# A change to a kernel

A Trainium2 kernel in raw Bass. Each change is traced through the code before it is run; then its result is given, and at the end why.

## The inputs

From the reference program:

~~~python
D_MODEL = 1024
BATCH = 1
SEQ = 256
DEPTH = 1
PLE_DIM = 256
D_CONF = D_MODEL // 2
D_SC = D_MODEL // 2
N_GROUPS_CONF = 8
N_GROUPS_SC = 8
CONF_KERNEL = 31
SC_KERNEL = 3
FFN_KERNEL = 3
D_FF = 2816
EPS = 1e-6
W_IN_COLS = 2 * D_CONF + 3 * D_SC + 2 * D_MODEL
HEAD_DIM = 64
SWA_Q_HEADS = 8
SWA_KV_HEADS = 2
SWA_GROUP = SWA_Q_HEADS // SWA_KV_HEADS
WINDOW = 128
DIFF_HEADS = 4
DIFF_V_DIM = 2 * HEAD_DIM
SWA_WIDTH = SWA_Q_HEADS * HEAD_DIM
DIFF_WIDTH = DIFF_HEADS * DIFF_V_DIM
MIX_WIDTH = SWA_WIDTH + DIFF_WIDTH
QA_COLS = SWA_Q_HEADS * HEAD_DIM
KA_COLS = SWA_KV_HEADS * HEAD_DIM
VA_COLS = SWA_KV_HEADS * HEAD_DIM
QB_COLS = DIFF_HEADS * 2 * HEAD_DIM
KB_COLS = DIFF_HEADS * 2 * HEAD_DIM
VB_COLS = DIFF_HEADS * DIFF_V_DIM
IN_COLS = QA_COLS + KA_COLS + VA_COLS + QB_COLS + KB_COLS + VB_COLS
Q_BLOCK = 128
D_FF_2 = 4 * D_MODEL
CONV_WIDTH = 3
_drawn_inputs = setup_inputs
def setup_inputs(seed=0):
    out = dict(first_inputs(seed))
    for name, value in second_inputs(seed + 1).items():
        if name != "x":
            out[name + "_2"] = value
    return out
def setup_inputs(seed=0):
    import zlib
    import numpy as np
    out = dict(_drawn_inputs(seed))
    spreads = {}
    factors = {'b_gate': 8.0,
     'ln_a_b': 4.768,
     'conv_f_b': 4.076,
     'g_ple': 5.335,
     'diff_lq1_2': 6.161,
     'diff_lk1_2': 5.218,
     'conv_b_2': 3.421,
     'diff_lq2_2': 64.0,
     'diff_lk2_2': 64.0}
    for name, (base, spread) in spreads.items():
        noise = np.random.default_rng([zlib.crc32(name.encode()), seed]).standard_normal(out[name].shape)
        drawn = base * np.exp(spread * noise) if base else spread * noise
        out[name] = __import__('jax').numpy.asarray(drawn.astype(out[name].dtype))
    for name, factor in factors.items():
        out[name] = (out[name] * factor).astype(out[name].dtype)
    return out
~~~

## The kernel

This version passes the check below. Parts that the changes do not touch are left out, as marked.

~~~python
import math
from contextlib import ExitStack
import numpy as np
import concourse.bass as bass
from concourse import mybir
P = 128
TOK = 256
D = 1024
DC = D // P
D_CONF = D_SC = 512
CK = D_CONF // P
TAPS_A, TAPS_B, TAPS_F = 31, 3, 3
# ... lines 13 to 17 left out
HD = 64
EPS = 1e-6
SWA_HEADS, DIFF_HEADS = 8, 4
LAMBDA_INIT = 0.8 - 0.6 * math.exp(-0.3 * 0)
# ... lines 22 to 59 left out
LATE_STEP = 16
OUT2_BEGUN = 4
OUT2_SIDE = (4, 5)
def make_steps():
    steps = [dict(unit=u if u < len(IN2_TILES) else None, copies=[], v_trans=None, pair=None,
                  score=None, trans=None, pv=None, y_sum=None, y_scale=None, y_chunks=[], out2=None)
# ... lines 66 to 75 left out
    for i in range(5):
        at = (7 if i == 0 else 7 + 2 * i) + 5
        steps[at]["y_sum"], steps[at + 1]["y_scale"] = i, i
        steps[at + 2]["y_chunks"] = [0, 1] if i == 0 else [3 + i]
        if i == 0:
            steps[at + 3]["y_chunks"] = [2, 3]
    there = 0
    for n, step in enumerate(steps):
        if 0 <= n - len(IN2_TILES) < OUT2_BEGUN:
            step["out2"] = (n - len(IN2_TILES), there)
        there += len(step["y_chunks"])
# ... lines 87 to 90 left out
for _step in STEPS:
    _tiles = [IN2_TILES[_step["unit"]]] if _step["unit"] is not None else []
    _y_tiles = [("y", _c) for _c in _step["y_chunks"][:1] if _c < LATE_Y]
    _v_tiles = [("v_T", _step["v_trans"])] if _step["v_trans"] is not None else []
# ... lines 95 to 98 left out
CHUNK0 = {}
_n = 0
for _name, _chunks in [("h_in", DC), ("s", CK), ("a", CK), ("mix", DC), ("f", FC), ("y", DC), ("f2", FC2)]:
    CHUNK0[_name] = _n
# ... lines 103 to 112 left out
ALL_ADDED = ("up", "gate")
SQ, ADD = {}, {}
for _name in NORMS:
    for _c in range(CK if _name == "ln" else DC):
        for _key in [("final", _c), ("final_g", _c)] if _name == "final" else [(_name, _c)]:
            SQ[_key] = len(SQ) + 1
            if _name != "up2" and 0 < _c < (CK if _name == "ln" else DC) - (_name not in ALL_ADDED):
                ADD[_key] = len(ADD) + 1
SQ_SRC0 = {"up": 0, "gate": DC, "final": 2 * DC, "up2": 3 * DC}
SCALES = {"in": 1, "up": 2, "gate": 3, "final": 4, "up2": 5}
SCALED0 = {"in": 0, "up": IN_DEFERRED, "gate": IN_DEFERRED + 2 * FC,
           "up2": IN_DEFERRED + 2 * FC + DC}
# ... lines 125 to 130 stand in the diff
assert sum(CONV_STEPS[:LN_MEAN]) >= 2 * TAPS_A
def on_pool(u):
    if UNIT0["in2"] <= u < UNIT0["up2"] + LEAD:
        return False
    if u < UNIT0["b_out"]:
        return 4 <= u and (u % 2 == 1 or u % RING == 0 and u > IN_DEFERRED)
    if u < UNIT0["up"]:
        return u % 2 == 1 and u not in (UNIT0["ple"] + 1, UNIT0["ple"] + 3)
    if UNIT0["gate"] + LEAD <= u < UNIT0["in2"] or u == UNIT0["down"] + LEAD:
        return False
    return u % RING == 3 and u != UNIT0["up"] + LEAD
VEC_COLS = [("g_mix", DC), ("b_gate", 2 * DC), ("conv_a_w", CK * TAPS_A), ("conv_a_b", CK),
            ("ln_a_g", CK), ("ln_a_b", CK), ("conv_b_w", CK * TAPS_B), ("g_ffn", DC),
            ("conv_f_w", FC * TAPS_F), ("conv_f_b", FC), ("g_ple", DC), ("g_final", DC),
            ("attn_pre_g_2", DC), ("swa_out_g_2", 4), ("diff_subln_g_2", 1), ("attn_post_g_2", DC),
# ... lines 146 to 165 left out
def tile_release():
    r = {}
    for i in range(CK):
        r[2 * i], r[2 * i + 1] = ("pad_ready", i + 1), ("sig_ready", i + 1)
        r[8 + 3 * i], r[9 + 3 * i] = ("sig_ready", CK + i + 1), ("sconv_step", 3 * i + 3)
        r[10 + 3 * i] = ("op_lo", CHUNK0["s"] + i + 1)
        r[TILE0["b_out"] + i] = ("mix_step", i + 1)
        r[TILE0["ple"] + i] = ("branch_ready", i + 1)
        r[TILE0["a_out"] + i] = ("op_lo", CHUNK0["mix"] + 2 * i + 2)
    for n in range(2 * DC):
        r[20 + n] = ("gates_ready", n + 1)
    for c in range(DC):
        r[TILE0["o"] + c] = ("sq_src", SQ_SRC0["up"] + c + 1)
        r[TILE0["down"] + c] = ("sq_src", SQ_SRC0["gate"] + c + 1)
        r[TILE0["gate"] + c] = ("sq_src", SQ_SRC0["final"] + c + 1)
        r[TILE0["out2"] + c] = ("branch_ready", 4 + c + 1)
    for j in range(FC):
        r[TILE0["up"] + 2 * j] = ("taps_done", 2 * j + 2)
        r[TILE0["up"] + 2 * j + 1] = ("src_ready", CHUNK0["f"] + j + 1)
# ... lines 185 to 191 stand in the diff
def build(nc, d):
    f32, f32r = mybir.dt.float32, mybir.dt.float32r
    ALU, ACT, AX = mybir.AluOpType, mybir.ActivationFunctionType, mybir.AxisListType
    ds = bass.ds
    with ExitStack() as ctx:
        sem = lambda name: ctx.enter_context(nc.semaphore(name))
        at = [(nc.sbuf_base + 31) // 32 * 32]
        def aligned(offset, size):
            step = 64 if size >= 1024 else 32
            return (offset + step - 1) // step * step
        def sb(name, shape, dt=f32, offset=None, past=0):
            size = 4 * math.prod(shape[1:])
            if offset is not None:
                return nc.alloc_sbuf_tensor_at(name, shape, dt, offset=offset)
            at[0] = aligned(at[0] - past, size) + past
            t = nc.alloc_sbuf_tensor_at(name, shape, dt, offset=at[0])
            at[0] += size
# ... lines 209 to 215 stand in the diff
        lexp = sb("lexp", [P, 2])
        neg_lam = sb("neg_lam", [P, 1])
        sinks = sb("sinks", [P, SWA_HEADS])
        mean_sq = sb("mean_sq", [P, 4])
        inv_ms = sb("inv_ms", [P, 2])
        rstd_in2 = sb("rstd_in2", [P, 2])
        rstd, post_rstd = sb("rstd", [P, 4]), sb("post_rstd", [P, 2])
        minus_half = sb("minus_half", [P, 8])
        o_ss = sb("o_ss", [P, 2, 2])
        o_ms, o_rstd = sb("o_ms", [P, 2]), sb("o_rstd", [P, 2])
        zeros, unused = ones_over[:, P + 1:P + 2], ones_over[:, P + 2:P + 3]
# ... lines 227 to 243 left out
        src = [sb(f"src{i}", [P, TOK]) for i in range(2)]
# ... lines 245 to 288 left out
        y_a, y_b = place("y_a", [P, 2, 512]), place("y_b", [P, 2, 512])
        y_hi, y_lo = place("y_hi", [P, DC, TOK], f32r), place("y_lo", [P, DC, TOK], f32r)
# ... lines 291 to 293 left out
        y_ss = place("y_ss", [P, 5, 2])
        y_ms, y_rstd = place("y_ms", [P, 5, 2]), place("y_rstd", [P, 5, 2])
        bank = [ctx.enter_context(nc.psum_tensor(f"bank{i}", [P, 512], f32)) for i in range(8)]
        stat, rbc = bank[4], bank[5]
        a_pad = [bank[6], bank[7], bank[4], bank[5]]
        a_value = [pad[:, TAPS_A - 1:TAPS_A - 1 + TOK] for pad in a_pad]
        late_y = [bank[6], bank[7]]
        score_ps, probT_ps, pv_ps = [bank[6], bank[7]], bank[4], bank[5]
        def y_tile(c):
            if c >= LATE_Y:
                return late_y[(c - LATE_Y) % 2][:, 0:TOK]
            half = c % 2 if c < 4 else 0
# ... lines 306 to 311 stand in the diff
            return bank[UP2_BANKS[0]][:, TOK:] if name == "up2" else stat
        def rbc_of(name):
            return bank[UP2_BANKS[1]][:, TOK:] if name == "up2" else rbc
        def ff_tile(name, n, turn):
            if name == "up2":
                return bank[UP2_BANKS[RING * (turn % 2) + n]][:, 0:TOK]
            return bank[slot(TILE0[name] + n)][:, 0:TOK]
        def in_tile(u):
            if u < IN_DEFERRED:
                return a_value[IN_VALUES.index(u)] if u in IN_VALUES else bank[IN_BANKS[u]][:, 0:TOK]
            return bank[slot(u)][:, 0:TOK]
        def s_tile(i):
# ... lines 324 to 344 left out
        src_ready = sem("src_ready")
        first_in, first_hi, first_lo = sem("first_in"), sem("first_hi"), sem("first_lo")
        op_hi, op_lo = sem("op_hi"), sem("op_lo")
# ... lines 348 to 361 left out
        gg_ready = sem("gg_ready")
# ... lines 363 to 397 left out
        y_ms_done, y_rstd_done, y_norm = sem("y_ms_done"), sem("y_rstd_done"), sem("y_norm")
        yT_done = sem("yT_done")
# ... lines 400 to 421 left out
        def _(sp):
            def load(name, i, wait, col=0):
                s, n = wait
                if n is not None:
# ... lines 426 to 481 left out
        def _(pool):
            nc.gpsimd.memset(minus_half[:], -0.5).then_inc(pool_const, 1)
            pool.wait_ge(pool_const, 1)
            def rest_of_unit(u, it=0, blocks=None):
                if u < N_UNITS and on_pool(u):
# ... lines 487 to 489 left out
                    nc.gpsimd.tensor_tensor(w_lo[s][:, cols], raw[s][:, cols],
                                            w_hi[s][:, cols].bitcast(f32), ALU.subtract
# ... lines 492 to 517 left out
            for u in range(1, UNIT0["b_out"] - 1):
# ... lines 519 to 521 left out
                if u in (24, 26):
                    c = u // 2 - 12
                    pool.wait_ge(p_hi_ready, c + 1)
                    nc.gpsimd.tensor_tensor(p_lo[:, c, :], p_raw[:, c, :],
                                            p_hi[:, c, :].bitcast(f32), ALU.subtract
# ... lines 527 to 567 left out
            nc.gpsimd.tensor_tensor(rstd_in2[:], rstd[:, 0:2], rstd[:, 2:4], ALU.mult
                                    ).then_inc(rstd_ready, 1)
            for n, step in enumerate(STEPS):
                if step["y_scale"] is not None:
                    i = step["y_scale"]
                    pool.wait_ge(y_ms_done, i + 1)
                    nc.gpsimd.tensor_tensor(y_rstd[:, i, :], y_ms[:, i, :], minus_half[:, 0:2],
                                            ALU.pow).then_inc(y_rstd_done, 1)
                if 0 < n <= len(IN2_TILES):
                    rest_of_unit(UNIT0["in2"] + n + LEAD)
                if 3 <= n < 3 + DC:
# ... lines 579 to 583 left out
                    nc.gpsimd.tensor_scalar(X[:, c, :], X[:, c, :], vcol("g_final", c), None,
                                            ALU.mult).then_inc(x_final, 1)
                    pool.wait_ge(x_final, 2 * c + 1)
                    nc.gpsimd.tensor_tensor(X[:, c, :], X[:, c, :], scales[:, 1, :], ALU.mult
# ... lines 588 to 618 left out
        def _(act):
            def round_unit(u, it=0, blocks=None):
# ... lines 621 to 627 left out
                nc.scalar.activation(hi_of(u)[:, cols], raw[s][:, cols], ACT.Copy).then_inc(hi_ready, 1)
# ... lines 629 to 631 left out
            def square(name, c, source, scale=1.0):
# ... lines 633 to 648 left out
                nc.scalar.activation(to, source, ACT.Square, scale=scale).then_inc(sq_ready, 1)
            def gained(name, c, gain):
                nc.scalar.activation((h2_hi if name in ("in", "in2") else h_hi)[:, c, :],
                                     X[:, c, :], ACT.Copy, scale=gain).then_inc(h_hi_ready, 1)
# ... lines 653 to 656 left out
            def keep_scales(name, parts=1):
                act.wait_ge(rbc_ready, NORM[name] + 1)
                nc.scalar.activation(scales[:, 0:parts, :].rearrange("p s t -> p (s t)"),
                                     rbc_of(name)[:, 0:parts * TOK], ACT.Copy).then_inc(scales_ready, 1)
            def round_chunk(n, hi):
                act.wait_ge(src_ready, n + 1)
                nc.scalar.activation(hi, src[n % 2][:], ACT.Copy).then_inc(op_hi, 1)
# ... lines 664 to 670 left out
            for c in range(DC):
                act.wait_ge(x_in[c // 2], 16)
                gained("in", c, g_first[:, c:c + 1])
                if c == 1:
                    act.wait_ge(first_in, 16)
                    nc.scalar.activation(w_hi[0][:, first_half(0)], raw[0][:, first_half(0)], ACT.Copy
                                         ).then_inc(first_hi, 1)
                if c == 3:
                    act.wait_ge(raw_in[0], 16)
                    nc.scalar.activation(w_hi[0][:, first_half(1)], raw[0][:, first_half(1)], ACT.Copy
# ... lines 681 to 693 left out
            def round_in(c):
                round_chunk(CHUNK0["h_in"] + c, h_hi[:, c, :])
# ... lines 696 to 712 left out
            def round_s(i):
                act.wait_ge(src_ready, CHUNK0["s"] + i + 1)
                nc.scalar.activation(s_hi[:, i, :], s_tile(i), ACT.Copy).then_inc(op_hi, 1)
            act.wait_ge(p_in, 16)
            for c in range(2):
                nc.scalar.activation(p_hi[:, c, :], p_raw[:, c, :], ACT.Copy
                                     ).then_inc(p_hi_ready, 1)
            for i in range(CK):
                for r in range(3):
# ... lines 722 to 725 left out
                    if r == 0:
                        act.wait_ge(unit_done, u + 1)
                        act.wait_ge(pad_ready, i + 1)
                        nc.scalar.activation(ev[i][:], in_tile(u), ACT.Copy
                                             ).then_inc(sig_ready, 1)
            act.wait_ge(vec_in, 16)
            for n in range(2 * DC):
# ... lines 733 to 742 left out
                nc.scalar.activation(g[:, c, :], in_tile(u), ACT.Sigmoid,
                                     bias=vcol("b_gate", b)).then_inc(gates_ready, 1)
            def keep_embedding(i):
                act.wait_ge(unit_done, UNIT0["ple"] + i + 1)
                nc.scalar.activation(branch[:, 2 * i:2 * i + 2, :].rearrange("p c t -> p (c t)"),
                                     bank[slot(TILE0["ple"] + i)][:], ACT.Copy
                                     ).then_inc(branch_ready, 1)
            def silu_sigmoid(c):
                act.wait_ge(ln_step, CK + c + 1)
                nc.scalar.activation(ev[c][:], conv[:, c, :], ACT.Sigmoid,
                                     bias=vcol("ln_a_b", c), scale=vcol("ln_a_g", c)
                                     ).then_inc(silu_ready, 1)
            def round_a(c):
                round_chunk(CHUNK0["a"] + c, a_hi[:, c, :])
# ... lines 757 to 765 left out
            round_a(2)
            ahead(UNIT0["b_out"] + 3)
            round_a(3)
            for i in range(4):
                ahead(UNIT0["ple"] + i)
                keep_embedding(i)
            for i in range(4):
                ahead(UNIT0["a_out"] + i)
                act.wait_ge(src_ready, CHUNK0["mix"] + 2 * i + 2)
                nc.scalar.activation(h2_hi[:, 2 * i:2 * i + 2, :].rearrange("p c t -> p (c t)"),
                                     bank[slot(TILE0["a_out"] + i)][:], ACT.Copy).then_inc(op_hi, 2)
            for c in range(DC):
# ... lines 778 to 784 stand in the diff
                nc.scalar.activation(ev[q][:], cg[q][:], ACT.Gelu_apprx_tanh).then_inc(gelu_ready, 1)
            def keep_x(b):
                act.wait_ge(xT_done, b + 1)
                for half in range(2):
                    nc.scalar.activation(X_tok[:, b, o_cols(half)], xT_ps[b][half][:], ACT.Copy
                                         ).then_inc(xT_kept, 1)
            def keep_branch_tok(b, half):
                act.wait_ge(branchT_done, b + 1)
                nc.scalar.activation(branch_tok[:, b, o_cols(half)], branch_ps[b][half][:], ACT.Copy,
                                     scale=post_rstd[:, b:b + 1]).then_inc(branchT_kept, 1)
            def feed_forward(name, it, value_conv, w, b, first=False, last_blocks=None, turn=0):
                base, n0 = UNIT0[name], FF_CHUNK0[name]
                per_pair = 2 if value_conv else 1
                for n in range(RING):
# ... lines 799 to 817 left out
                    if r == 0 or value_conv:
                        act.wait_ge(scaled, RING * it + (SCALED0[name] + n + 1))
                        col = per_pair * j + r
                        nc.scalar.activation((cg if r == 0 else cv)[q][:],
                                             ff_tile(name, n, turn), ACT.Identity,
                                             bias=vcol(b, col), scale=vcol(w, 3 * col + 2)
                                             ).then_inc(tap_ready, 1)
                    if r == 1 and not (first and q == 0):
                        round_hidden(n0, j - 1, 1 - q)
# ... lines 827 to 831 left out
            for n in range(DC):
# ... lines 833 to 835 left out
                if n == 0:
                    round_hidden(CHUNK0["f"], FC - 1, 1)
                ahead(UNIT0["down"] + 2 * n + 1)
                if n > 0:
                    gained_and_squared("gate", "gate", n - 1, vcol("g_ple", n - 1))
            gained_and_squared("gate", "gate", DC - 1, vcol("g_ple", DC - 1))
            def final_chunk(c):
                gained_and_squared("final", "in2", c, gg[:, c:c + 1])
                square("final_g", c, X[:, c, :], vcol("g_final", c))
            act.wait_ge(gg_ready, 1)
# ... lines 846 to 862 left out
            def copy_v(i):
# ... lines 864 to 866 left out
                nc.scalar.activation(to, bank[slot(IN2_TILE["v_T", i])][:, 0:TOK].rearrange(
                    "p (b n) -> p b n", b=2), ACT.Copy).then_inc(v_ready, 1)
# ... lines 869 to 873 left out
                                         accum_out=row_sum[:, m, b:b + 1]).then_inc(exp_done, 1)
            def copy_prob_T(m):
                act.wait_ge(trans_done, m + 1)
                if m >= 2:
                    act.wait_ge(pv_done, m - 1)
                nc.scalar.activation(prob_T[m % 2][:], probT_ps[:, 0:3 * P], ACT.Copy
                                     ).then_inc(probT_done, 1)
            def y_squares(i):
                act.wait_ge(y_done, 2 * (8 if i == 0 else 8 + 2 * i))
                for b in range(2):
                    part = y_a[:, b, :] if i == 0 else y_b[:, b, P * (i - 1):P * i]
                    if 2 * i + b:
# ... lines 886 to 894 stand in the diff
                    keep_scales("final", 2)
                    act.wait_ge(lam_step, 2)
                    nc.scalar.activation(lexp[:], lsum[:], ACT.Exp).then_inc(lam_exp, 1)
                if step["v_trans"] is not None:
                    copy_v(step["v_trans"])
                if step["trans"] is not None:
# ... lines 901 to 910 stand in the diff
                    ahead(UNIT0["in2"] + n)
            def keep_branch(name, norm, c, unit, gain):
                act.wait_ge(unit_done, unit + 1)
                source = out2_tile(c)
                square(norm, c, source)
                nc.scalar.activation(branch[:, c, :], source, ACT.Copy, scale=vcol(gain, c)
                                     ).then_inc(branch_ready, 1)
            for c in range(DC):
                u = UNIT0["out2"] + c
                if c > len(OUT2_SIDE):
                    ahead(u)
                if c == OUT2_BEGUN:
# ... lines 923 to 926 left out
            for c in range(DC):
                gained_and_squared("up2", "up2", c, vcol("ffn_pre_g_2", c))
# ... lines 929 to 935 left out
            def o_squares(half, b):
# ... lines 937 to 942 left out
                nc.scalar.activation(o_sq[:], o_tile(half, b)[:], ACT.Square, scale=D ** -0.5,
                                     accum_out=o_ss[:, b, half:half + 1]).then_inc(o_ss_done, 1)
            for r in range(32):
# ... lines 946 to 948 left out
                if r == 1:
                    round_hidden(CHUNK0["f2"], FC2 - 1, 1)
# ... lines 951 to 955 left out
        def _(dve):
            def rest_of_unit(u, it=0, blocks=None):
# ... lines 958 to 962 left out
                nc.vector.tensor_tensor(lo_of(u)[:, cols], raw[s][:, cols],
                                        hi_of(u)[:, cols].bitcast(f32), ALU.subtract
# ... lines 965 to 968 left out
            def gained_rest(name, c, gain):
                hi, lo = (h2_hi, h2_lo) if name in ("in", "in2") else (h_hi, h_lo)
                dve.wait_ge(h_hi_ready, DEFERRED0[name] + c + 1)
                nc.vector.scalar_tensor_tensor(lo[:, c, :], X[:, c, :], gain,
                                               hi[:, c, :].bitcast(f32), ALU.mult, ALU.subtract
# ... lines 974 to 982 left out
            def mean_square(name):
# ... lines 984 to 993 left out
                nc.vector.tensor_tensor(mean_sq[:, 2:4], stat[:, 2:4], inv_ms[:], ALU.mult
# ... lines 995 to 998 left out
            def scale_in(u):
# ... lines 1000 to 1002 left out
                nc.vector.tensor_tensor(in_tile(u), in_tile(u), scales[:, 0, :], ALU.mult
                                        ).then_inc(scaled, 1)
            def scale_tile(name, n, t, u, it=0, turn=0):
# ... lines 1006 to 1009 left out
                nc.vector.tensor_tensor(tile, tile, scales[:, 0, :], ALU.mult).then_inc(scaled, 1)
            def src_free(n):
                if n >= 2:
                    dve.wait_ge(op_lo, n - 1)
            def rest_of_chunk(n, hi, lo):
                dve.wait_ge(op_hi, n + 1)
                nc.vector.tensor_tensor(lo, src[n % 2][:], hi.bitcast(f32), ALU.subtract
                                        ).then_inc(op_lo, 1)
# ... lines 1018 to 1023 left out
            def rest_of_first(half, here, done):
                dve.wait_ge(*here)
                nc.vector.tensor_tensor(w_lo[0][:, first_half(half)], raw[0][:, first_half(half)],
                                        w_hi[0][:, first_half(half)].bitcast(f32), ALU.subtract
# ... lines 1028 to 1043 left out
            def conv_steps(first, last):
                for n in range(first, min(last, 2 * TAPS_A)):
                    pair, k = divmod(n, TAPS_A)
                    tap = TAPS_A - 1 if k == 0 else k - 1
                    for r in range(2):
                        i = 2 * pair + r
                        w = vcol("conv_a_w", i * TAPS_A + tap)
                        if k == 0:
                            dve.wait_ge(pad_ready, i + 1)
                            nc.vector.tensor_scalar(conv[:, i, :], a_pad[i][:, tap:tap + TOK],
                                                    w, vcol("conv_a_b", i), ALU.mult, ALU.add
                                                    ).then_inc(conv_step, 1)
                        else:
                            dve.wait_ge(conv_step, 2 * n + r - 1)
                            nc.vector.scalar_tensor_tensor(conv[:, i, :], a_pad[i][:, tap:tap + TOK],
                                                           w, conv[:, i, :], ALU.mult, ALU.add
# ... lines 1060 to 1067 left out
            def in_sources(first):
                for c in (first, first + 1):
                    n = CHUNK0["h_in"] + c
                    src_free(n)
                    nc.vector.scalar_tensor_tensor(src[n % 2][:], X[:, c, :], g_first[:, c:c + 1],
                                                   rbc[:, 0:TOK], ALU.mult, ALU.mult
                                                   ).then_inc(src_ready, 1)
            def in_rests(first):
                for c in (first, first + 1):
                    rest_of_chunk(CHUNK0["h_in"] + c, h_hi[:, c, :], h_lo[:, c, :])
            def pad_a(i):
                dve.wait_ge(sig_ready, i + 1)
                nc.vector.tensor_tensor(a_value[i], in_tile(2 * i), ev[i][:], ALU.mult
# ... lines 1081 to 1096 left out
            dve.wait_ge(src_ready, CHUNK0["h_in"] + DC)
# ... lines 1098 to 1106 left out
            def rest_s(i):
                dve.wait_ge(op_hi, CHUNK0["s"] + i + 1)
                nc.vector.tensor_tensor(s_lo[:, i, :], s_tile(i), s_hi[:, i, :].bitcast(f32),
                                        ALU.subtract).then_inc(op_lo, 1)
            for i in range(CK):
                for r in range(3):
                    u = 8 + 3 * i + r
                    ahead(u)
                    if r == 1:
                        dve.wait_ge(sig_ready, CK + i + 1)
                        dve.wait_ge(unit_done, u + 1)
                        nc.vector.tensor_tensor(cv_pad[:, i, TAPS_B - 1:], in_tile(u),
                                                ev[i][:], ALU.mult).then_inc(pad_ready, 1)
                    if r == 2:
                        dve.wait_ge(sconv_step, 3 * i + 3)
                        dve.wait_ge(unit_done, u + 1)
                        nc.vector.tensor_tensor(s_tile(i), s_tile(i), sconv[:, i % 2, :], ALU.mult
                                                ).then_inc(src_ready, 1)
# ... lines 1125 to 1127 left out
                    if r == 1:
                        sc = in_tile(u)
                        dve.wait_ge(pad_ready, CK + i + 1)
                        nc.vector.tensor_scalar(sc, cv_pad[:, i, 2:2 + TOK],
                                                vcol("conv_b_w", 3 * i + 2), None, ALU.mult
                                                ).then_inc(sconv_step, 1)
                        for tap in (0, 1):
                            dve.wait_ge(sconv_step, 3 * i + 1 + tap)
                            nc.vector.scalar_tensor_tensor(sc if tap == 0 else sconv[:, i % 2, :],
                                                           cv_pad[:, i, tap:tap + TOK],
                                                           vcol("conv_b_w", 3 * i + tap), sc,
                                                           ALU.mult, ALU.add).then_inc(sconv_step, 1)
# ... lines 1140 to 1144 left out
            def gate_branch(i):
                dve.wait_ge(unit_done, UNIT0["b_out"] + i + 1)
                dve.wait_ge(gates_ready, DC)
                nc.vector.tensor_tensor(mix[:, 2 * i:2 * i + 2, :],
                                        bank[slot(TILE0["b_out"] + i)][:],
                                        gate_b[:, 2 * i:2 * i + 2, :], ALU.mult
                                        ).then_inc(mix_step, 1)
            dve.wait_ge(mean_ready, 1)
            for c in range(CK):
                nc.vector.tensor_tensor(conv[:, c, :], conv[:, c, :], rbc[:, 0:TOK],
                                        ALU.subtract).then_inc(ln_step, 1)
# ... lines 1156 to 1161 left out
            def scale_chunk(c):
                nc.vector.tensor_tensor(conv[:, c, :], conv[:, c, :], rbc[:, 0:TOK], ALU.mult
                                        ).then_inc(ln_step, 1)
            def affine(c):
                dve.wait_ge(ln_step, CK + c + 1)
                nc.vector.tensor_scalar(tmp[c][:], conv[:, c, :], vcol("ln_a_g", c),
                                        vcol("ln_a_b", c), ALU.mult, ALU.add).then_inc(affine_done, 1)
            def silu_chunk(c):
                n = CHUNK0["a"] + c
                dve.wait_ge(silu_ready, c + 1)
                dve.wait_ge(affine_done, c + 1)
                src_free(n)
                nc.vector.tensor_tensor(src[n % 2][:], tmp[c][:], ev[c][:], ALU.mult
                                        ).then_inc(src_ready, 1)
            def rest_a(c):
                rest_of_chunk(CHUNK0["a"] + c, a_hi[:, c, :], a_lo[:, c, :])
# ... lines 1178 to 1187 left out
            affine(2)
            scale_chunk(3)
            silu_chunk(2)
            rest_a(1)
            affine(3)
            silu_chunk(3)
            rest_a(2)
            ahead(UNIT0["b_out"] + 3)
            rest_a(3)
            gate_branch(3)
            for i in range(4):
                ahead(UNIT0["ple"] + i)
# ... lines 1200 to 1205 stand in the diff
            dve.wait_ge(lam_step, 1)
            nc.vector.reduce_sum(lsum[:], lprod[:], axis=AX.X).then_inc(lam_step, 1)
            def pair_of(tile, i):
                return tile[:, 2 * i:2 * i + 2, :].rearrange("p c t -> p (c t)")
            def gated(i):
                dve.wait_ge(unit_done, UNIT0["a_out"] + i + 1)
                dve.wait_ge(gates_ready, 2 * DC)
                tile = bank[slot(TILE0["a_out"] + i)][:]
                nc.vector.tensor_tensor(tile, tile, pair_of(gate_a, i), ALU.mult).then_inc(mix_step, 1)
            def mixed(i):
                dve.wait_ge(mix_step, 4 + i + 1)
                tile = bank[slot(TILE0["a_out"] + i)][:]
                nc.vector.tensor_tensor(tile, tile, pair_of(mix, i), ALU.add).then_inc(src_ready, 2)
            def rest_mixed(i):
                dve.wait_ge(op_hi, CHUNK0["mix"] + 2 * i + 2)
                nc.vector.tensor_tensor(pair_of(h2_lo, i), bank[slot(TILE0["a_out"] + i)][:],
                                        pair_of(h2_hi, i).bitcast(f32), ALU.subtract
                                        ).then_inc(op_lo, 2)
# ... lines 1224 to 1231 left out
            def add_to_x(name, c, source, wait):
                dve.wait_ge(*wait)
                nc.vector.tensor_tensor(X[:, c, :], source, X[:, c, :], ALU.add
                                        ).then_inc(sq_src, 1)
            for c in range(DC):
# ... lines 1237 to 1240 left out
                if c > 0:
                    gained_rest("up", c - 1, vcol("g_ffn", c - 1))
            gained_rest("up", DC - 1, vcol("g_ffn", DC - 1))
            ahead(UNIT0["o"] + DC - 1)
            def rest_of_hidden(n0, j, q):
                dve.wait_ge(op_hi, j + (n0 + 1))
                nc.vector.tensor_tensor(f_lo[:, ds(j, 1), :], src[q][:],
                                        f_hi[:, ds(j, 1), :].bitcast(f32), ALU.subtract
                                        ).then_inc(op_lo, 1)
            def tap(name, k, tile, c, source, col, w):
# ... lines 1251 to 1254 left out
                nc.vector.scalar_tensor_tensor(c[:, k:TOK], source[:, 0:TOK - k],
                                               vcol(w, 3 * col + (2 - k)), c[:, k:TOK],
                                               ALU.mult, ALU.add).then_inc(taps_done, 1)
            def value_tap(name, k, j, q, w, turn):
                tap(name, k, 2 * j + 1, cv[q], ff_tile(name, 2 * q + 1, turn), 2 * j + 1, w)
            def multiply(name, j, q, value_conv):
# ... lines 1261 to 1267 left out
                dve.wait_ge(op_lo, j + (FF_CHUNK0[name] - 1))
                nc.vector.tensor_tensor(src[q][:], value, ev[q][:], ALU.mult
                                        ).then_inc(src_ready, 1)
            def feed_forward(name, it, value_conv, w, first=False, last_blocks=None, turn=0):
                base, t0, n0 = UNIT0[name], TILE0[name], FF_CHUNK0[name]
                per_pair = 2 if value_conv else 1
                for n in range(RING):
# ... lines 1275 to 1286 left out
                    if r == 0:
                        if begun and value_conv:
                            value_tap(name, 1, j - 1, 1 - q, w, turn_before)
                        if not first:
                            rest_of_hidden(n0, j - 2, q)
# ... lines 1292 to 1306 left out
            for c in range(DC):
                u = UNIT0["down"] + 2 * c
                if c == 0:
                    rest_of_hidden(CHUNK0["f"], FC - 2, 0)
                    multiply("up", FC - 1, 1, False)
                ahead(u)
                if c == 0:
                    rest_of_hidden(CHUNK0["f"], FC - 1, 1)
                ahead(u + 1)
                add_to_x("gate", c, bank[slot(TILE0["down"] + c)][:, 0:TOK], (unit_done, u + 2))
                if c > 0:
                    gained_rest("gate", c - 1, vcol("g_ple", c - 1))
            gained_rest("gate", DC - 1, vcol("g_ple", DC - 1))
            for c in range(DC + 1):
# ... lines 1321 to 1326 left out
                if c > 0:
                    tile = bank[slot(TILE0["gate"] + c - 1)][:, 0:TOK]
                    dve.wait_ge(pg_ready, c)
                    nc.vector.tensor_tensor(tile, tile, branch[:, c - 1, :], ALU.mult
                                            ).then_inc(res_step, 1)
                    add_to_x("final", c - 1, tile, (res_step, c))
                if c > 1:
                    gained_rest("in2", c - 2, gg[:, c - 2:c - 1])
                if 1 < c < DC - 1:
                    ahead(UNIT0["gate"] + c)
            gained_rest("in2", DC - 1, gg[:, DC - 1:DC])
            ahead(UNIT0["gate"] + DC - 1)
            def copy_out(tile, unit):
                kind, i = tile
                source = bank[slot(IN2_TILE[tile])]
                dve.wait_ge(unit_done, UNIT0["in2"] + unit + 1)
                dve.wait_ge(scales_ready, SCALES["final"])
                scale = HD ** -0.5 if kind[0] == "q" else 1.0
# ... lines 1345 to 1349 left out
                nc.vector.scalar_tensor_tensor(to, source[:, 0:TOK], scale, scales[:, 0, :],
                                               ALU.mult, ALU.mult).then_inc(copied, 1)
            def biased_max(m):
# ... lines 1353 to 1360 left out
                nc.vector.scalar_tensor_tensor(
# ... lines 1362 to 1364 left out
                    ALU.mult, ALU.add).then_inc(bias_done, 1)
# ... lines 1366 to 1369 left out
            def denominators(m):
# ... lines 1371 to 1377 left out
                nc.vector.tensor_scalar(rden[:, m, :], rden[:, m, :], neg_lam[:, 0:1], None,
                                        ALU.mult).then_inc(den_done, 1)
            def scaled_output(m):
# ... lines 1381 to 1383 left out
                for b in range(2):
                    if kind == "swa":
                        nc.vector.tensor_scalar(y_a[:, b, HD * h:HD * (h + 1)],
                                                pv_ps[:, HD * b:HD * (b + 1)],
                                                rden[:, m, b:b + 1], None, ALU.mult
                                                ).then_inc(y_done, 1)
                    else:
                        y, pv = y_b[:, b, P * h:P * (h + 1)], pv_ps[:, P * b:P * (b + 1)]
                        if part == 0:
                            nc.vector.tensor_scalar(y, pv, rden[:, m, b:b + 1], None, ALU.mult
                                                    ).then_inc(y_done, 1)
                        else:
                            dve.wait_ge(y_done, 2 * m)
                            nc.vector.scalar_tensor_tensor(y, pv, rden[:, m, b:b + 1], y, ALU.mult,
                                                           ALU.add).then_inc(y_done, 1)
            def y_mean_square(i):
# ... lines 1400 to 1423 stand in the diff
                if n == 0:
                    mean_square("final")
                if n < 3:
                    ahead(UNIT0["in2"] + n)
                if n == 4:
                    dve.wait_ge(lam_exp, 1)
                    nc.vector.scalar_tensor_tensor(neg_lam[:], lexp[:, 1:2], LAMBDA_INIT,
                                                   lexp[:, 0:1], ALU.subtract, ALU.subtract
# ... lines 1432 to 1458 stand in the diff
                    ahead(UNIT0["in2"] + n - 1)
            def scale_branch(c):
                nc.vector.tensor_tensor(tmp[c % 4][:], branch[:, c, :], rbc[:, 0:TOK], ALU.mult
                                        ).then_inc(res_step, 1)
            for c in range(1 + len(OUT2_SIDE), DC):
                ahead(UNIT0["out2"] + c)
            mean_square("post")
            dve.wait_ge(branch_ready, 4 + DC)
            dve.wait_ge(rbc_ready, NORM["post"] + 1)
            for c in range(DC):
                if c >= 4:
                    dve.wait_ge(sq_src, SQ_SRC0["up2"] + c - 3)
# ... lines 1471 to 1476 left out
                if c > 1:
                    gained_rest("up2", c - 2, vcol("ffn_pre_g_2", c - 2))
            for c in (DC - 2, DC - 1):
                gained_rest("up2", c, vcol("ffn_pre_g_2", c))
# ... lines 1481 to 1491 left out
            def with_gain(half, b):
                dve.wait_ge(o_ss_done, 2 * half + b + 1)
                nc.vector.tensor_tensor(o_gain[:, b, o_cols(half)], o_tile(half, b)[:],
                                        post_gain[:, o_cols(half)], ALU.mult).then_inc(o_gained, 1)
# ... lines 1496 to 1499 left out
            def add_result(b, half):
                dve.wait_ge(o_gained, 2 * half + b + 1)
                nc.vector.scalar_tensor_tensor(X_tok[:, b, o_cols(half)], o_gain[:, b, o_cols(half)],
                                               o_rstd[:, b:b + 1], X_tok[:, b, o_cols(half)],
                                               ALU.mult, ALU.add).then_inc(out_ready, 1)
# ... lines 1505 to 1510 left out
            for r in range(32):
                if r == 0:
                    value_tap("up2", 1, FC2 - 1, 1, "conv_w_2", 1)
                    rest_of_hidden(CHUNK0["f2"], FC2 - 2, 0)
# ... lines 1515 to 1519 left out
                if r == 2:
                    rest_of_hidden(CHUNK0["f2"], FC2 - 1, 1)
# ... lines 1522 to 1538 left out
        sems = dict(pad_ready=pad_ready, sig_ready=sig_ready, src_ready=src_ready,
                    mix_step=mix_step, branch_ready=branch_ready, gates_ready=gates_ready,
                    ms_ready=ms_ready, sq_src=sq_src, pg_ready=pg_ready, taps_done=taps_done, copied=copied,
                    v_ready=v_ready, sconv_step=sconv_step, op_lo=op_lo)
        @block.tensor
        def _(pe):
# ... lines 1545 to 1550 left out
            def products(ps, s, block0, ks, hi, lo, start, stop, ready=None, w=None):
                w_of = w or (w_hi[s], w_lo[s])
                for n, k in enumerate(ks):
                    if ready is not None:
# ... lines 1555 to 1562 left out
            def lagging(tiles, ks, hi, lo, hi_here, lo_here, start, stop):
                for k in list(ks) + [None]:
                    if k is not None:
# ... lines 1566 to 1570 left out
                    if k != ks[0]:
                        behind = ks[-1] if k is None else k - 1
                        pe.wait_ge(*lo_here(behind))
                        for ps, s in tiles:
                            last = nc.tensor.matmul(ps, w_hi[s][:, behind * P:(behind + 1) * P],
                                                    lo[:, behind, :], start=False,
                                                    stop=stop and k is None)
                            if stop and k is None:
                                last.then_inc(unit_done, 1)
            def chunk_rounded(name):
                return lambda k: (op_hi, CHUNK0[name] + k + 1)
            def deferred_rounded(name):
                return lambda k: (h_hi_ready, DEFERRED0[name] + k + 1)
            def chunk_ready(name):
                return lambda k: (op_lo, CHUNK0[name] + k + 1)
            def deferred_ready(name):
                return lambda k: (h_lo_ready, DEFERRED0[name] + k + 1)
            def mean_squares(name):
# ... lines 1589 to 1600 left out
                for n in range(len(parts)):
                    for b in range(2):
                        for k, part in enumerate(sums):
                            if part is last_sq and b == 0:
# ... lines 1605 to 1803 left out
            def transposes(m):
                pe.wait_ge(exp_done, 2 * (m + 1))
                source = pieces(m)
                if m >= 1:
                    pe.wait_ge(probT_done, m)
                for n in range(3):
                    last = nc.tensor.transpose(probT_ps[:, n * P:(n + 1) * P], source[:, n, :],
# ... lines 1811 to 1821 left out
                    pe.wait_ge(y_done, 2 * m)
                pt = prob_T[m % 2]
                nc.tensor.matmul(pv_ps[:, 0:width], pt[:, 0:P], v[:, 0, cols], start=True, stop=True)
                nc.tensor.matmul(pv_ps[:, width:2 * width], pt[:, P:2 * P], v[:, 0, cols],
                                 start=True, stop=False)
                nc.tensor.matmul(pv_ps[:, width:2 * width], pt[:, 2 * P:3 * P], v[:, 1, cols],
                                 start=False, stop=True).then_inc(pv_done, 1)
            def y_transposes(c):
                if ("y", c) in IN2_TILE:
                    bank_free(IN2_TILE["y", c])
                elif c < LATE_Y:
                    pass
# ... lines 1834 to 1840 stand in the diff
                    last = nc.tensor.transpose(y_tile(c)[:, b * P:(b + 1) * P], y, ident[:])
                last.then_inc(yT_done, 1)
            def out2_part(i, first, end):
                u, t = UNIT0["out2"] + i, TILE0["out2"] + i
                if first == 0:
                    unit_here(u)
                    if i == OUT2_SIDE[0]:
                        pe.wait_ge(probT_done, N_MAPS)
                    elif i == OUT2_SIDE[1]:
                        pe.wait_ge(y_done, 2 * N_MAPS)
                    else:
                        bank_free(t)
                last = products(out2_tile(i), slot(u), first, range(first, end), y_hi, y_lo,
# ... lines 1854 to 1856 left out
            for n, step in enumerate(STEPS):
                if n >= len(IN2_TILES) and step["out2"] is not None:
# ... lines 1859 to 1865 left out
                elif n > 1 and step["unit"] is not None:
                    project(step["unit"])
                if n != LATE_STEP:
                    for c in step["y_chunks"]:
                        y_transposes(c)
                if step["pv"] is not None:
                    value_product(step["pv"])
                if step["v_trans"] is not None:
                    transpose_v(step["v_trans"])
                if step["trans"] is not None:
                    transposes(step["trans"])
                if step["pair"] is not None:
                    score_pair(step["pair"])
                if n == LATE_STEP:
                    for c in step["y_chunks"]:
# ... lines 1881 to 1945 left out
            for half in range(2):
# ... lines 1947 to 1949 left out
                for r in range(by_unit):
                    u, end = UNIT0["down2"] + 16 * half + r, r == FC2 // 2 - 1
                    unit_here(u)
                    if half == 0:
                        for k in (2 * r, 2 * r + 1):
                            pe.wait_ge(*chunk_ready("f2")(k))
# ... lines 1956 to 1974 left out
def units_of(w, k_blocks, order=None):
    K, N = w.shape
    t = w.reshape(K // P, P, N // P, P).transpose(2, 0, 1, 3)
    if order is not None:
# ... lines 1979 to 2038 left out
~~~

## The check

Each version is built for the chip and then run in the instruction-level simulator with its race detector on. The run must end, and the outputs must be finite and agree with the reference within bounds. A version can fail by a data race, a semaphore race, a deadlock, NaN or inf, wrong values, a read of memory that it has not written, or a refusal by the build. The simulator fills memory that was never written with NaN and refuses most reads of bytes that still belong to an earlier tile. The race detector takes semaphore waits and drains, with what follows from them, as order. Queue order serves between TensorE's matmuls and transposes, except in the row-tile case below; on another engine it does not order a compute instruction's write after an earlier compute instruction's read, whatever the distance. It also counts as data races, when nothing orders them, two engines on one PSUM bank and 32-partition quadrant, reads included; two matmuls from different row tiles of one tiling mode into one bank and quadrant; and two Pool instructions in which different Q7 cores both read or both write the same 16 partitions, the cores being counted from each operand's start partition. A wait on an engine's compute instruction covers its earlier compute instructions. Most reads of SBUF or PSUM bytes last written under another tensor's name are refused, padding included.

## Change 1, to the kernel above

~~~diff
--- before.py
+++ after.py
@@ -125,6 +125,7 @@
 TAP0 = {"up": 0, "up2": FC}
 TAPS_DONE0 = {"up": 0, "up2": 2 * FC}
 GELU0 = {"up": 0, "up2": FC}
+SRC_BEFORE = {CHUNK0["f"]: CHUNK0["f"], CHUNK0["f2"]: CHUNK0["f2"] - DC}
 FF_CHUNK0 = {"up": CHUNK0["f"], "up2": CHUNK0["f2"]}
 CONV_STEPS = [0 if u < 8 else (2, 1, 2)[(u - 8) % 3] if u < 20 else 3 if u < LN_MEAN else 0
               for u in range(36)]
@@ -185,7 +186,7 @@
     for t in range(2 * FC2):
         r[TILE0["up2"] + t] = ("taps_done", TAPS_DONE0["up2"] + 2 * t + 2)
     for tile, t in IN2_TILE.items():
-        r[t] = ("src_ready", CHUNK0["y"] + tile[1] + (2 if tile[1] < 4 else 1)) if tile[0] == "y" else \
+        r[t] = ("op_lo", CHUNK0["y"] + tile[1] + (2 if tile[1] < 4 else 1)) if tile[0] == "y" else \
             ("v_ready", tile[1] + 1) if tile[0] == "v_T" else ("copied", COPIED[tile])
     return r
 RELEASE = tile_release()
@@ -209,7 +210,7 @@
             return t
         vec = sb("vec", [P, N_VEC])
         ident = sb("ident", [P, P])
-        gg = sb("gg", [P, DC])
+        gg, subln_gain = sb("gg", [P, DC]), sb("subln_gain", [P, 1])
         g_first = sb("g_first", [P, DC])
         ones_over = sb("ones_over", [P, P + 3])
         lsum = sb("lsum", [P, 2])
@@ -306,6 +307,8 @@
             return bank[IN2_TILE["y", c - half] % RING][:, half * TOK:(half + 1) * TOK]
         def vcol(name, i):
             return vec[:, ds(COL[name] + i, 1)]
+        def y_gain(c):
+            return vcol("swa_out_g_2", c) if c < 4 else subln_gain[:]
         xT_ps = [[bank[6], bank[7]], [bank[n] for n in UP2_BANKS[0:2]]]
         branch_ps = [[bank[n] for n in UP2_BANKS[4:6]], [bank[n] for n in UP2_BANKS[6:8]]]
         def stat_of(name):
@@ -778,7 +781,7 @@
                 ahead(UNIT0["o"] + c)
                 gained_and_squared("up", "up", c, vcol("g_ffn", c))
             def round_hidden(n0, j, q):
-                act.wait_ge(src_ready, j + (n0 + 1))
+                act.wait_ge(src_ready, j + (SRC_BEFORE[n0] + 1))
                 nc.scalar.activation(f_hi[:, ds(j, 1), :], src[q][:], ACT.Copy).then_inc(op_hi, 1)
             def gelu(name, j, q, per_pair):
                 act.wait_ge(taps_done, 2 * per_pair * j + (TAPS_DONE0[name] + 2))
@@ -886,9 +889,18 @@
                         act.wait_ge(y_ss_done, 2 * i + b)
                     nc.scalar.activation(y_sq[:, 0:part.shape[-1]], part, ACT.Square,
                                          accum_out=y_ss[:, i, b:b + 1]).then_inc(y_ss_done, 1)
+            def round_y(c):
+                act.wait_ge(yT_done, (c // 2 * 2 + 2) if c < 4 else c + 1)
+                nc.scalar.activation(y_hi[:, c, :], y_tile(c), ACT.Copy, scale=y_gain(c)).then_inc(op_hi, 1)
+            def y_scaled(i):
+                act.wait_ge(y_rstd_done, i + 1)
+                for b in range(2):
+                    y = y_b[:, b, P * (i - 1):P * i]
+                    nc.scalar.activation(y, y, ACT.Copy, scale=y_rstd[:, i, b:b + 1]).then_inc(y_norm, 1)
+            act.wait_ge(gg_ready, 2)
             for n, step in enumerate(STEPS):
                 for c in step["y_chunks"] if n != LATE_STEP else []:
-                    round_chunk(CHUNK0["y"] + c, y_hi[:, c, :])
+                    round_y(c)
                 if n < 3:
                     ahead(UNIT0["in2"] + n)
                 if n == 2:
@@ -901,10 +913,12 @@
                     copy_prob_T(step["trans"])
                 if 3 <= n < len(IN2_TILES) + len(OUT2_SIDE):
                     ahead(UNIT0["in2"] + n)
+                if step["y_scale"]:
+                    y_scaled(step["y_scale"])
                 if step["score"] is not None:
                     exps(step["score"])
                 for c in step["y_chunks"] if n == LATE_STEP else []:
-                    round_chunk(CHUNK0["y"] + c, y_hi[:, c, :])
+                    round_y(c)
                 if step["y_sum"] is not None:
                     y_squares(step["y_sum"])
                 if n == len(IN2_TILES) + len(OUT2_SIDE):
@@ -1200,6 +1214,8 @@
             nc.vector.tensor_tensor(gg[:], vec[:, COL["g_final"]:COL["g_final"] + DC],
                                     vec[:, COL["attn_pre_g_2"]:COL["attn_pre_g_2"] + DC], ALU.mult
                                     ).then_inc(gg_ready, 1)
+            nc.vector.tensor_scalar(subln_gain[:], vcol("diff_subln_g_2", 0), 1.0 - LAMBDA_INIT, None,
+                                    ALU.mult).then_inc(gg_ready, 1)
             dve.wait_ge(const_in, 32)
             nc.vector.tensor_tensor(lprod[:], lqk[:, 0:4:2, :], lqk[:, 1:4:2, :], ALU.mult
                                     ).then_inc(lam_step, 1)
@@ -1400,24 +1416,16 @@
                 dve.wait_ge(y_ss_done, 2 * (i + 1))
                 nc.vector.tensor_scalar(y_ms[:, i, :], y_ss[:, i, :], 1.0 / (512 if i == 0 else P),
                                         EPS, ALU.mult, ALU.add).then_inc(y_ms_done, 1)
-            def y_scaled(i):
-                dve.wait_ge(y_rstd_done, i + 1)
+            def swa_scaled():
+                dve.wait_ge(y_rstd_done, 1)
                 for b in range(2):
-                    y = y_a[:, b, :] if i == 0 else y_b[:, b, P * (i - 1):P * i]
-                    nc.vector.tensor_scalar(y, y, y_rstd[:, i, b:b + 1], None, ALU.mult
-                                            ).then_inc(y_norm, 1)
-            def y_gained(c):
-                n = CHUNK0["y"] + c
-                dve.wait_ge(yT_done, (c // 2 * 2 + 2) if c < 4 else c + 1)
-                src_free(n)
-                source = y_tile(c)
-                if c < 4:
-                    nc.vector.tensor_scalar(src[n % 2][:], source, vcol("swa_out_g_2", c), None,
-                                            ALU.mult).then_inc(src_ready, 1)
-                else:
-                    nc.vector.tensor_scalar(src[n % 2][:], source, vcol("diff_subln_g_2", 0),
-                                            1.0 - LAMBDA_INIT, ALU.mult, ALU.mult
-                                            ).then_inc(src_ready, 1)
+                    nc.vector.tensor_scalar(y_a[:, b, :], y_a[:, b, :], y_rstd[:, 0, b:b + 1], None,
+                                            ALU.mult).then_inc(y_norm, 1)
+            def rest_of_y(c):
+                dve.wait_ge(op_hi, CHUNK0["y"] + c + 1)
+                nc.vector.scalar_tensor_tensor(y_lo[:, c, :], y_tile(c), y_gain(c),
+                                               y_hi[:, c, :].bitcast(f32), ALU.mult, ALU.subtract
+                                               ).then_inc(op_lo, 1)
             for n, step in enumerate(STEPS):
                 if step["y_scale"] is not None:
                     y_mean_square(step["y_scale"])
@@ -1432,27 +1440,19 @@
                                                    ).then_inc(lam_step, 1)
                 for tile, unit in step["copies"]:
                     copy_out(tile, unit)
-                if n != LATE_STEP:
-                    for c in step["y_chunks"]:
-                        y_gained(c)
                 if step["trans"] is not None:
                     denominators(step["trans"])
                 if step["pv"] is not None:
                     scaled_output(step["pv"])
-                if step["y_scale"] is not None and n >= LATE_STEP:
-                    y_scaled(step["y_scale"])
                 for c in step["y_chunks"] if n != LATE_STEP else []:
-                    rest_of_chunk(CHUNK0["y"] + c, y_hi[:, c, :], y_lo[:, c, :])
+                    rest_of_y(c)
                 if step["score"] is not None:
                     biased_max(step["score"])
                 if n == LATE_STEP:
                     for c in step["y_chunks"]:
-                        y_gained(c)
-                if n == LATE_STEP:
-                    for c in step["y_chunks"]:
-                        rest_of_chunk(CHUNK0["y"] + c, y_hi[:, c, :], y_lo[:, c, :])
-                if step["y_scale"] is not None and n < LATE_STEP:
-                    y_scaled(step["y_scale"])
+                        rest_of_y(c)
+                if step["y_scale"] == 0:
+                    swa_scaled()
                 if 3 <= n <= len(IN2_TILES) + 1:
                     ahead(UNIT0["in2"] + n)
                 if n == len(IN2_TILES) + 3:
@@ -1834,7 +1834,7 @@
                 elif c < LATE_Y + 2:
                     pe.wait_ge(bias_done, N_MAPS - 1 + c - LATE_Y)
                 else:
-                    pe.wait_ge(src_ready, CHUNK0["y"] + c - 1)
+                    pe.wait_ge(op_lo, CHUNK0["y"] + c - 1)
                 pe.wait_ge(y_norm, 2 if c < 4 else 2 * (c - 3) + 2)
                 for b in range(2):
                     y = (y_a if c < 4 else y_b)[:, b, (c % 4) * P:(c % 4 + 1) * P]
~~~

### Trace

**Step 1. The hunks in order.**
- New table `SRC_BEFORE`: the `src_ready` base for chunks of f and f2; f2 loses `DC` = 8.
- `tile_release`: y tiles are released by `op_lo` instead of `src_ready`.
- New SBUF tensor `subln_gain` [P, 1] beside `gg`.
- New helper `y_gain(c)`: a vec column for c < 4, else `subln_gain`.
- `round_hidden` waits on `src_ready` through `SRC_BEFORE`.
- ACT gains `round_y` (PSUM `y_tile(c)` to `y_hi`, `op_hi` +1), `y_scaled` (in place on `y_b`, `y_norm` +1 each) and a wait `gg_ready` >= 2.
- ACT step loop: `round_y` replaces `round_chunk`; `y_scaled` runs for i >= 1.
- DVE writes `subln_gain`, `gg_ready` +1.
- DVE: `y_scaled` and `y_gained` go; `swa_scaled` (i = 0 only) and `rest_of_y` (reads PSUM `y_tile(c)` and `y_hi`, writes `y_lo`, `op_lo` +1) come in.
- DVE loop: the order follows these names.
- `y_transposes`: chunk 7 waits on `op_lo` instead of `src_ready`.

**Step 2. The count on `src_ready`.** The eight y chunks no longer increment it. Chunks of f come before y in the order h_in, s, a, mix, f, y, f2, so f keeps its base. The first f2 product brings the count to `CHUNK0["f2"] - 8 + 1`, which is what `j + (SRC_BEFORE[n0] + 1)` gives at j = 0. Both keys, `CHUNK0["f"]` and `CHUNK0["f2"]`, are the only values passed as `n0` in the printed calls. `multiply` waits on `op_lo`, which still counts y through `rest_of_y`, so its base `FF_CHUNK0 - 1` holds. The count agrees.

**Step 3. `subln_gain`.** DVE writes it from `vcol("diff_subln_g_2", 0)` times `1.0 - LAMBDA_INIT`, and `gg_ready` reaches 2. ACT waits `act.wait_ge(gg_ready, 2)` before its step loop, so `round_y(4)` reads finished bytes. DVE's own read in `rest_of_y(4)` follows `dve.wait_ge(op_hi, ...)`, raised by ACT after that wait, so the write is ordered there too. Only DVE increments `gg_ready` in the printed lines, so 1 and 2 are not ambiguous. Growth is about one 32-byte unit; the total cannot be formed from the printed lines.

**Step 4. The step numbers.** `at = (7 if i == 0 else 7 + 2*i) + 5` gives 12, 14, 16, 18, 20 for i = 0..4. Scales fall at 13, 15, 17, 19, 21. Chunks: step 14 has [0, 1], step 15 has [2, 3], step 16 has [4], then 18: [5], 20: [6], 22: [7]. `LATE_STEP` is 16.

**Step 5. Does `y_norm` now have two incrementers that a wait can confuse?** DVE adds 2 at step 13 (i = 0); ACT adds 2 for each i >= 1, first at step 15. PE's wait for chunks 0 to 3 is `y_norm` >= 2. ACT reaches `y_scaled(1)` only after `round_y(0)`, which waits `yT_done` >= 2, itself after PE passed `y_norm` >= 2. Chunk 4 waits for 4, which needs both DVE increments and ACT's two. This stays ordered.

**Step 6. Can the moved scaling deadlock?** At step 15 ACT's `y_scaled(1)` needs `y_rstd_done` 2, from Pool after `y_ms_done` 2, from DVE's `y_mean_square(1)` at the head of its step 15. That needs `y_ss_done` 4, from ACT's `y_squares(1)` at the end of its step 14. DVE's step 14 needs `op_hi` for chunks 0 and 1, raised at the head of ACT's step 14. No printed edge runs back.

**Step 7. Operand rules.** `round_y` is an ACT Copy with a [P, 1] scale, a PSUM source and an SBUF destination. `rest_of_y` has one PSUM tensor input, `y_tile(c)`, and one SBUF tensor, `y_hi`. The Trainium skill's PSUM page allows a VectorE instruction at most one PSUM tensor input, and this has one.

**Step 8. Release of y tiles.** `op_lo` >= `CHUNK0["y"] + c + 2` for the pair means that both `rest_of_y` reads have ended, and each waited for its `op_hi`; ACT's reads are therefore covered as well. A later PE write into the bank is ordered. The late-chunk wait `op_lo` >= `CHUNK0["y"] + c - 1` likewise covers chunk c - 2, the last holder of that late bank.

**Step 9. Who reads the pair's bank at step 14?** `y_tile(c)` returns `bank[IN2_TILE["y", c - half] % RING][:, half*TOK:(half+1)*TOK]` with `half = c % 2` for c < 4. Chunks 0 and 1 share one bank: columns 0:256 and 256:512, all 128 partitions. Formerly DVE alone read it, in `y_gained`, and ACT read `src`. Now two engines read it.

ACT issues `round_y(0)` then `round_y(1)`, both waiting only for `yT_done` >= 2. The first raises `op_hi` to Y+1. DVE's `rest_of_y(0)` waits `op_hi` >= Y+1 and then reads columns 0:256 of the bank. Meanwhile `round_y(1)` reads columns 256:512 of it. Is anything between them?

**Step 10. Looking for an order.** For `round_y(1)` after `rest_of_y(0)`: ACT's wait would have to name `op_lo` or something that follows from it, and `round_y` names only `yT_done`, which does not. For the other direction, `rest_of_y(0)` would need Y+2, and it asks for Y+1. Before `rest_of_y(0)` in DVE's step 14 stand `copy_out`, `denominators` and `scaled_output`. PE issues `value_product` before `transposes` in a step, so the map it multiplies had its `copy_prob_T` in an earlier ACT step; likewise the exponentials behind a transpose come from an earlier step. ACT's `round_y` pair leads step 14, so those waits reach back only to ACT's step 13 or earlier. Some wait lines in these helpers are left out, but the order of PE's step keeps them off `round_y(1)`.

The Trainium skill's PSUM page states that ScalarE and VectorE reading one bank and quadrant collide even at disjoint columns, reads against reads included. The check counts that as a data race.

**Step 11. The other trips.** Step 15 repeats it for chunks 2 and 3 in their shared bank. Chunks 4 to 7 take half 0 or a whole late bank, one chunk per step, and `rest_of_y(c)` follows the `round_y(c)` it waits for, so they do not pair up this way.

**Step 12. Weighing.** Counts, gain, release and the split `y_norm` hold. The one fault is the unordered pair `round_y(1)` on ACT and `rest_of_y(0)` on DVE in one PSUM bank, met at step 14 and not depending on timing to be unordered. The values would otherwise be right, so the forecast is that the race detector reports a PSUM bank conflict.

Verdict before the run: it fails with a data race (chance of passing: 5 in 100).

### Result

The version failed with a data race.

~~~text
PsumBankConflict: PSUM bank conflict (core 0): DVE READ(bank2) and the earlier Activation READ(bank2) both use PSUM bank 2, partitions 0-31, and nothing orders them: the earlier instruction is Activation instruction #390 and engine DVE is only synchronized with Activation instructions through #389.
Prior Instruction I-1725 : ACT Activation wait:S[yT_done]>=2 out=[dt.float32r@y_hi_151_set+256:[[2048, 128], [1, 256]]] in=[dt.float32@bank2_set+256:[[512, 128], [1, 256]], 0, dt.float32@vec_49_set+293:[[569, 128], [1, 1]], 0] func=ActivationFunctionType.Copy  update:S[op_hi]++1
Current Instruction I-3525 : DVE TensorScalarPtr wait:S[op_hi]>=47 out=[dt.float32r@y_lo_152_set:[[2048, 128], [1, 256]]] in=[dt.float32@bank2_set:[[512, 128], [1, 256]], dt.float32@vec_49_set+292:[[569, 128], [1, 1]], dt.float32@y_hi_151_set:[[2048, 128], [1, 256]]] op0=AluOpType.mult reverse0=False op1=AluOpType.subtract reverse1=False apply_transpose=False is_tensor_scalar_addr=False is_scalar_tensor_tensor=True is_tensor_tensor_scan=False negate_second_output=False  update:S[op_lo]++1
~~~

## Trying a fix

Steps 9 and 10 found this. Activation #390 is `round_y(1)`, reading `bank2` from column 256; I-3525 is `rest_of_y(0)`, whose `op_hi` >= 47 (`CHUNK0["y"]` = 46) covers ACT only through #389, `round_y(0)`. The repair must count both of the pair's roundings, chunks 2 and 3 of step 11 included.

~~~diff
--- before.py
+++ after.py
@@ -1423,5 +1423,5 @@
                                             ALU.mult).then_inc(y_norm, 1)
             def rest_of_y(c):
-                dve.wait_ge(op_hi, CHUNK0["y"] + c + 1)
+                dve.wait_ge(op_hi, CHUNK0["y"] + ((c // 2 * 2 + 2) if c < 4 else c + 1))
                 nc.vector.scalar_tensor_tensor(y_lo[:, c, :], y_tile(c), y_gain(c),
                                                y_hi[:, c, :].bitcast(f32), ALU.mult, ALU.subtract
~~~

`rest_of_y(0)` and `rest_of_y(1)` now wait for 48, the next pair for 50, so both ACT reads of a shared bank end before DVE's first. No deadlock follows: `round_y(1)` needs only `yT_done` >= 2, as `round_y(0)` does, and no `op_lo` of the pair. Chunks 4 to 7 keep their counts. What remains is a second fault behind left-out lines, such as a later user of the late banks or the SBUF total; neither looks likely. Chance of passing: 88 in 100.

The patched version passed the check.

The pass confirms that the longer `op_hi` wait closes the conflict and that no later fault stops this check; the patched version was not run on a chip. It cures the fault: both pairs have their ACT reads ordered before DVE's. It gives up the overlap of `rest_of_y(0)` with `round_y(1)`, and of `rest_of_y(2)` with `round_y(3)`, which is the conflict itself. The one line serves both pairs, but no run tested the second alone.

## Why change 1 failed

The rule is in the check's text: two engines on one PSUM bank and quadrant need an order, reads included. The Trainium skill's PSUM page agrees, for disjoint columns too. A chip would be exposed as well: that page measured `PSUM_COLLISION` and wrong read data when such reads overlap.

The trace in hindsight. The forecast was right; steps 9 and 10 decided it.

Step 11 has a detail wrong: chunks 4 to 7 take "half 0 or a whole late bank", but `late_y[(c - LATE_Y) % 2][:, 0:TOK]` is columns 0:256 of 512. Its conclusion holds, since one chunk uses the bank at a time.

Step 10 rested partly on left-out lines of `denominators` and `scaled_output`. The message settles that doubt: DVE was synchronized with ACT only through `round_y(0)`.

To carry over. When a change lets two engines use the same PSUM bank and quadrant, check that every access by one is ordered, one way or the other, with every access by the other, reads against reads and disjoint columns included.
